# A change to a kernel

A Trainium2 kernel in raw Bass. Each change is traced through the code before it is run; then its result is given, and at the end why.

## The inputs

From the reference program:

~~~python
D_MODEL = 1024
BATCH = 1
SEQ = 1024
DEPTH = 2
DEC_BATCH = 8
DEC_SEQ = 1
PAST_LEN = 4096
PAGE_SIZE = 128
N_EVEN = (DEPTH + 1) // 2
N_ODD = DEPTH // 2
MIX_W = D_MODEL
A_W = MIX_W // 2
B_W = MIX_W - A_W
H_B = 8
HD_B = B_W // H_B
CONV_A_W = 3
Q_BLOCK = 128
E_IN = 3 * A_W + 3 * B_W + H_B
C_W = MIX_W // 2
H_C = 4
DK_C = C_W // H_C
CHUNK = 128
P_W = MIX_W - C_W
POOL_WINDOWS = (2, 4, 8, 16)
POOL_G = P_W // len(POOL_WINDOWS)
POOL_PREV = max(POOL_WINDOWS) - 1
O_IN = 4 * C_W + 2 * H_C + P_W
D_FF = ((8 * D_MODEL // 3 + 127) // 128) * 128
FFN_CONV_W = 3
EPS = 1e-6
kernel_name = 'hybrid_conv_fox_mlstm_pool_step'
~~~

The reference program's inputs, by name, type and shape:

~~~text
x_prompt: float32 [1, 1024, 1024]
x_sample: float32 [8, 1, 1024]
cache_k: float32 [1, 320, 128, 8, 64]
cache_v: float32 [1, 320, 128, 8, 64]
cache_logf: float32 [1, 320, 128, 8]
state_conv_a: float32 [1, 8, 2, 512]
state_mlstm_c: float32 [1, 8, 4, 128, 128]
state_mlstm_n: float32 [1, 8, 4, 128]
state_mlstm_m: float32 [1, 8, 4]
state_pool: float32 [1, 8, 15, 512]
state_ffn_conv: float32 [2, 8, 2, 2816]
page_table: int32 [8, 32]
norm_mix: float32 [2, 1024]
norm_ffn: float32 [2, 1024]
norm_final: float32 [1024]
w_in_even: float32 [1, 1024, 3080]
b_forget_even: float32 [1, 8]
conv_a: float32 [1, 3, 512]
w_out_even: float32 [1, 1024, 1024]
w_in_odd: float32 [1, 1024, 2568]
b_igate_odd: float32 [1, 4]
b_fgate_odd: float32 [1, 4]
w_pool_odd: float32 [1, 4, 128, 128]
pool_scale_odd: float32 [1, 512]
w_out_odd: float32 [1, 1024, 1024]
w_up: float32 [2, 1024, 5632]
ffn_conv_w: float32 [2, 3, 2816]
ffn_conv_b: float32 [2, 2816]
w_down: float32 [2, 2816, 1024]
~~~

## The kernel

This version passes the check below. Parts that the changes do not touch are left out, as marked.

~~~python
from contextlib import ExitStack
import numpy as np
import concourse.bass as bass
from concourse import mybir
F32 = mybir.dt.float32
F32R = mybir.dt.float32r
I32 = mybir.dt.int32
ALU = mybir.AluOpType
ACT = mybir.ActivationFunctionType
AX = mybir.AxisListType
RMAX = bass.bass_isa.ReduceOp.max
P = 128
D = 1024
ND = D // P
TP = 1024
NB = TP // P
B = 8
T = TP + B
BANKS = 3
TC = T // BANKS
PAGES = 32
PG = 4
GROUPS = B * PAGES // PG
HB, HD = 8, 64
HC, DK = 4, 128
NW = 4
# ... lines 27 to 29 left out
SLOTS = 3
# ... lines 31 to 48 left out
CVW = 2 + T + 6
# ... lines 50 to 57 left out
T_N0, T_GE, T_IE = 0, 1, 2
# ... lines 59 to 103 left out
ORDER = attention_order()
ROUNDS = []
for _k in range(HB * NB):
    ROUNDS.append((ROUNDS[-1] if ROUNDS else 0) + BLOCKS[_k % NB] // 4 + 1)
PT_ROUNDS = ROUNDS[-1]
# ... lines 109 to 120 stand in the diff
        eng.wait_ge(sem, value)
class Own:
    def __init__(self, eng, sem):
        self.eng, self.sem, self.n = eng, sem, 0
# ... lines 125 to 133 left out
def trunk(nc, a, o):
    with ExitStack() as ctx:
        E = ctx.enter_context
        def sb(name, shape, dt=F32):
            return E(nc.sbuf_tensor(name, shape, dt))
        def sem(name):
            return E(nc.semaphore(name))
        XT = sb("XT", [P, ND, T])
        with nc.sbuf_tensor("HF", [P, 2, ND * T], F32) as HF:
# ... lines 143 to 149 left out
        with nc.sbuf_tensor("KT", [P, NW, T], F32) as KT:
            pass
        KLO = sb("KLO", [P, NW, T], F32R)
        with nc.sbuf_tensor("QT", [P, NW, T], F32) as QT:
            pass
        with nc.sbuf_tensor("QLO", [P, NW, T], F32R) as QLO:
# ... lines 156 to 158 left out
        SCR = sb("SCR", [P, B, PAGES, HB])
        QB = sb("QB", [P, 2, NW * P])
        with nc.sbuf_tensor("GA", [HB, T], F32) as GA:
            pass
        FHI = sb("FHI", [HB, T], F32R)
        with nc.sbuf_tensor("GB", [HB, T], F32) as GB:
# ... lines 165 to 179 left out
        MX = sb("MX", [P, B, HB])
        MXA = sb("MXA", [P, B, HB])
        RSS = MX
# ... lines 183 to 193 left out
        with nc.sbuf_tensor("PW", [P, NW, P], F32) as PW:
            pass
        KTMP = sb("KTMP", [P, 2, PAGES, HB])
        SBC = sb("SBC", [P, HC, 3, B])
        G = [E(nc.psum_tensor(f"G{s}", [P, BANKS, 512], F32)) for s in range(2)]
        M0 = E(nc.psum_tensor("M0", [P, 512], F32))
        M1 = E(nc.psum_tensor("M1", [P, 512], F32))
        XF = XT[:].rearrange("p c t -> p (c t)")
        KF = KT[:].rearrange("p c t -> p (c t)")
        VF = VTOK[:].rearrange("p c t -> p (c t)")
        GF = [g[:].rearrange("p a b -> p (a b)") for g in G]
# ... lines 205 to 213 stand in the diff
        LG = VF[:, 0:2048].rearrange("p (s q h) -> p s q h", s=2, h=HB)
        LT = VF[:, 2048:4096].rearrange("p (s h g) -> p s h g", s=2, h=HB)
        TMP = [XT[:, 4], XT[:, 5]]
        CVX = XF[:, 6 * T:6 * T + CVW]
        NEGF = [XT[:, 4, 0:TP], XT[:, 7, 0:TP]]
        SC = [XT[:, 5], XT[:, 6]]
        PTS = [WRAW[:, 0], WRAW[:, 1]]
# ... lines 221 to 228 stand in the diff
        HR = [VF[:, 0:T], VF[:, T:2 * T]]
        PX = XF[:, 0:PXW]
        PD = [XF[:, PXW:2 * PXW], XF[:, 2 * PXW:3 * PXW]]
        SX = XF[:, 3 * PXW:3 * PXW + B * 16].rearrange("p (b r) -> p b r", r=16)
        PZ = [XT[:, 6], XT[:, 7]]
        C0 = HF[:, 0, 0:HC * B * DK].rearrange("p (s e) -> p s e", e=DK)
        VB = HF[:, 1, 0:B * 512].rearrange("p (b f) -> p b f", b=B)
        AROW, MROW = GA[0:HC, 0:TP], GB[0:HC, 0:TP]
        TROW = SCR[:].rearrange("p b g h -> p (b g h)")[0:HC, 0:T]
        MAXROW = TROW[:, 0:TP]
        SPOOL = SCR[:].rearrange("p b g h -> p (b g h)")[:, 1548:1548 + NW * B * PREV].rearrange(
# ... lines 240 to 251 left out
        def by3(x):
            return x.rearrange("p (b t) -> p b t", b=BANKS)
# ... lines 254 to 256 left out
        par_in = sem("par_in")
        pages_in = sem("pages_in")
        fpar_in = sem("fpar_in")
        loaded = sem("loaded")
        qrow_sbuf = sem("qrow_sbuf")
# ... lines 262 to 277 stand in the diff
        fout_ready = sem("fout_ready")
        outs = sem("outs")
        fpb_ready = sem("fpb_ready")
# ... lines 281 to 319 left out
        ssum = sem("ssum")
        qk_new = sem("qk_new")
# ... lines 322 to 328 left out
        back_lo = sem("back_lo")
        back_lo_dve = sem("back_lo_dve")
# ... lines 331 to 361 left out
        back_hi = sem("back_hi")
# ... lines 363 to 366 left out
        sshift = sem("sshift")
        sprob = sem("sprob")
# ... lines 369 to 384 left out
        kd_mul = sem("kd_mul")
        k_mul = sem("k_mul")
        k_added = sem("k_added")
        cvx_zero = sem("cvx_zero")
        smax_ready = sem("smax_ready")
        smax_all = sem("smax_all")
# ... lines 391 to 396 left out
        def _(sp):
            sp.dma_start(XT[:, :, 0:TP], a["xp"]).then_inc(x_in, 16)
            sp.dma_start(XT[:, :, TP:T], a["xs"]).then_inc(x_in, 16)
            sp.dma_start(CON[:], a["con"]).then_inc(par_in, 16)
            sp.dma_start(PT[:], a["pt"]).then_inc(pages_in, 16)
            sp.dma_start(GWR[:], a["gw"]).then_inc(par_in, 16)
            sp.dma_start(PRM[:], a["prm"]).then_inc(par_in, 16)
            sp.dma_start(SELC[:], a["selc"]).then_inc(par_in, 16)
            sp.dma_start(FPRM[:], a["fprm"][0]).then_inc(fpar_in, 16)
            def bcast_row(t, row):
                return t[bass.ds(row, 1), :].to_broadcast([P, NW * P])
            def pages_of(g):
                return nc.values_load_multi_w_load_instructions(
                    PT[0:1, g * PG:(g + 1) * PG], engines=(mybir.EngineType.SP,), min_val=0,
                    max_val=a["ck"].shape[0] - 1,
# ... lines 412 to 449 stand in the diff
            sp.dma_start(XT[:, :, 0:TP], a["xp"]).then_inc(x_in, 16)
            sp.dma_start(XT[:, :, TP:T], a["xs"]).then_inc(x_in, 16)
            sp.wait_ge(fout_ready, NF)
# ... lines 453 to 455 left out
            sp.wait_ge(h_raw, 3 * BANKS * ND)
# ... lines 457 to 463 left out
            sp.wait_ge(tile_done, T_P[3] + 1)
            sp.dma_start(C0, a["c0"]).then_inc(c0_in, 16)
            for b in range(B):
                sp.dma_start(VB[:, b], bcast_row(o["v_scr"], b)).then_inc(vb_in, 16)
# ... lines 468 to 476 left out
            sp.wait_ge(cst_ready, HC * NB)
# ... lines 478 to 492 left out
        def _(pe):
# ... lines 494 to 499 left out
            def unit(u, t, free, lo):
                slot = u % SLOTS
                pe.wait_ge(w_lo, lo)
                wait(pe, tile_free[t % 2], free)
# ... lines 504 to 506 left out
                mm.then_inc(tile_done, 1)
            def plain_unit(u, t):
                unit(u, t, t // 2, u + 1)
            def norm(n):
                t = T_N[n]
                pe.wait_ge(sq_summed, (n + 1) * (ND - 1))
                wait(pe, tile_free[t % 2], t // 2)
                for b in range(BANKS):
                    pe.matmul(psum_tile(t)[:, b], ones, third(ACC, b), start=True, stop=True
                              ).then_inc(tile_done if b == BANKS - 1 else sq_psum, 1)
# ... lines 517 to 521 left out
            def normed_tiles(n, tiles):
# ... lines 523 to 525 left out
                for b in range(BANKS):
                    for k in range(ND):
                        pe.wait_ge((h_lo_dve, h_lo_pool)[k % 2], (n * BANKS + b) * (ND // 2) + k // 2 + 1)
                        for t, out, weights, _ in tiles:
# ... lines 530 to 533 left out
                            if b == BANKS - 1 and k == ND - 1:
                                mm.then_inc(tile_done, 1)
            def first_tiles(order, tiles):
                for t, _, _, ready in tiles:
                    pe.wait_ge(*ready)
                    pe.wait_ge(tile_free[t % 2], t // 2)
                for n, (k, waits) in enumerate(order):
                    for done, value in waits:
                        pe.wait_ge(done, value)
                    for t, out, weights, _ in tiles:
                        mm = passes(out, *weights(k), HHI[:, k], HLO[:, k], n == 0, n == ND - 1)
                        if n == ND - 1:
                            mm.then_inc(tile_done, 1)
            def values_turned(j, layer):
                t = (T_IE if layer == 0 else T_IO) + 8 + j
                pe.wait_ge(tile_free[t % 2], freed(t))
                for r in range(2):
                    n = (layer * NW + j) * 2 + r
                    wait(pe, vt_sbuf, n)
# ... lines 553 to 556 left out
            def forgets_turned(r):
# ... lines 558 to 560 left out
                wait(pe, lt_sbuf, r)
# ... lines 562 to 564 left out
            def forgets_summed(r):
# ... lines 566 to 568 left out
                wait(pe, bias_sbuf, r)
# ... lines 570 to 576 left out
            pe.wait_ge(par_in, 16 * PAR_LOADS)
            norm(0)
            normed_tiles(0, [gate_tile(0, T_GE), unit_tile(U_IE, T_IE)])
            for u in range(24):
# ... lines 581 to 586 left out
                if u == 4:
                    pe.wait_ge(lt_sbuf, 4)
                    for s in range(2):
                        pe.wait_ge(tile_free[s], freed(T_IE + 2 + s))
                    for j in range(NW):
                        mm = pe.transpose(M0[0:B, j * P:(j + 1) * P], QT[:, j, TP:T], ident)
# ... lines 593 to 595 left out
                    values_turned(u - 9, 0)
            def values(g):
                b, p0 = g // 8, (g % 8) * PG
                if g == 0:
# ... lines 600 to 609 stand in the diff
                pe.wait_ge(v_masked, b + 1)
                for c in range(NW):
                    mm = pe.matmul(M0[:, 64 + b * NW + c:65 + b * NW + c], VM[b % 2][:, c * P:(c + 1) * P],
                                   ones[:, 0:1], start=True, stop=True)
# ... lines 614 to 628 left out
            def sample_sums():
                pe.wait_ge(ssum, 1)
                pe.wait_ge(qk_new, 1)
# ... lines 632 to 638 left out
            def turns(h, qb, k):
                pe.wait_ge(p_ready, k + 1)
                for r in range(qb // 4 + 1):
                    n = rounds[0]
                    wait(pe, pt_sbuf, n - 1)
# ... lines 644 to 648 left out
            def results(h, qb, k, batch=None):
                pe.wait_ge(pt_sbuf, ROUNDS[k])
                wait(pe, o_sbuf, k)
# ... lines 652 to 662 left out
            for x, item in enumerate(ORDER):
                wait(pe, s_free[x % 2], x // 2)
# ... lines 665 to 675 left out
                else:
# ... lines 677 to 682 left out
                    pe.wait_ge(o_sbuf, (2 * j + 2) * NB)
# ... lines 684 to 689 left out
                k = item[1] * NB + item[2]
                for g in range(VALUES[k - 1] if k else 0, VALUES[k]):
                    values(g)
                if len(late) == 2:
                    results(*late.pop(0), BATCH_SUMMED.get(k))
                late.append((item[1], BLOCKS[item[2]], k))
# ... lines 696 to 703 stand in the diff
            def mlp(layer):
                tb, ub = T_F[layer], U_F[layer]
                norm(2 * layer + 1)
                def down(t, u, plus, hid):
                    pe.wait_ge(hid_lo, hid)
                    for m in range(ND):
                        tt = t + m
                        pe.wait_ge(tile_free[tt % 2], plus(tt // 2))
                        for jj in range(2):
                            slot = (u + jj) % SLOTS
                            mm = passes(psum_tile(tt), WHI[:, slot, m * P:(m + 1) * P], WLO[:, slot, m * P:(m + 1) * P],
                                        HIDH[:, jj], HIDL[:, jj], jj == 0, jj == 1)
                        mm.then_inc(tile_done, 1)
# ... lines 717 to 730 left out
            for u in range(20):
# ... lines 732 to 748 left out
                if u == 15:
                    pe.wait_ge(vrow_sbuf, 1)
                    pe.wait_ge(srows_ready, 1)
                    for h in range(HC):
                        mm = pe.matmul(M0[:, h * 3 * B:(h + 1) * 3 * B], ident[0:HC, h:h + 1].to_broadcast([HC, P]),
                                       SROWS[:].rearrange("p k b -> p (k b)")[:, 0:3 * B], start=True, stop=True)
                    mm.then_inc(srows_psum, 1)
# ... lines 756 to 762 stand in the diff
                            mm = pe.matmul(psum_tile(t)[:, c], PW[:, g], PZ[g % 2][:, c * TC:(c + 1) * TC],
                                           start=True, stop=True)
                        mm.then_inc(tile_done, 1)
            def sample_results(b):
# ... lines 767 to 771 left out
                for h in range(HC):
                    mm = pe.matmul(M0[:, 192 + h * B + b:193 + h * B + b], C0[:, b * HC + h], QT[:, h, TP + b:TP + b + 1],
# ... lines 774 to 778 left out
            def chunk_in(i):
                ch, h = divmod(i, HC)
                cols = slice(ch * P, (ch + 1) * P)
                wait(pe, xa_sbuf, i - 1)
# ... lines 783 to 787 left out
                pe.transpose(x[:, 3 * P:4 * P], KT[:, h, cols], ident).then_inc(xa_psum, 1)
            def chunk_out(i):
# ... lines 790 to 793 left out
                wait(pe, cst_ready, i - 3)
                wait(pe, hc_ready, i - 1)
                wait(pe, cst_ready, i - 1)
# ... lines 797 to 812 left out
            pe.wait_ge(hc_ready, HC * NB)
            pe.wait_ge(cst_ready, HC * NB)
# ... lines 815 to 822 left out
        def _(act):
            own = Own(act, own_act)
            A = nc.scalar.activation
            def load(u):
                if u < U_END:
                    wait(act, w_lo, u - SLOTS + 1)
# ... lines 829 to 833 left out
            def high(u):
                if u < U_END:
                    act.wait_ge(w_loaded[u % SLOTS], 16 * (u // SLOTS + 1))
                    if u >= SLOTS:
                        act.wait_ge(tile_done, last_tile(u - SLOTS) + 1)
# ... lines 839 to 843 left out
            def evacuate(out, t, func=ACT.Copy, rows=P, **kw):
                act.wait_ge(tile_done, t + 1)
# ... lines 846 to 855 left out
            def norm(n, halves=True):
# ... lines 857 to 859 left out
                for b in range(BANKS):
                    if b < BANKS - 1:
                        act.wait_ge(sq_psum, n * (BANKS - 1) + b + 1)
                    else:
                        act.wait_ge(tile_done, t + 1)
                    A(third(RSTD, b), psum_tile(t)[:, b], ACT.Sqrt, bias=PRM[:, O_EPS:O_EPS + 1], scale=1.0 / D
                      ).then_inc(tile_free[t % 2] if b == BANKS - 1 else std_ready, 1)
                if halves:
                    for b in range(BANKS):
                        for c in range(ND):
                            act.wait_ge(h_raw, (n * BANKS + b) * ND + c + 1)
# ... lines 871 to 881 left out
            act.wait_ge(par_in, 16 * PAR_LOADS)
# ... lines 883 to 891 left out
            def forgets_summed(r):
                half, hq = r // 2, r % 2
                act.wait_ge(bias_psum, r + 1)
                A(SCR[:, half * 4:half * 4 + 4, :, hq * 4:hq * 4 + 4].rearrange("p b g h -> p h (b g)"),
                  M1[:].rearrange("p (h g) -> p h g", g=P), ACT.Copy).then_inc(bias_sbuf, 1)
            norm(0)
            t = T_GE
            act.wait_ge(tile_done, t + 1)
# ... lines 900 to 908 left out
            for u in range(24):
# ... lines 910 to 912 left out
                elif u < 8:
                    evacuate(KT[:, j], t)
                    act.dma_start(o["k"][j], KT[:, j]).then_inc(act_outs, 16)
# ... lines 916 to 947 left out
            def pair_high(j):
                A(KHI[j][:, 0:TP], KT[:, j, 0:TP], ACT.Copy).then_inc(att_in_hi, 1)
                A(QHI[j][:, 0:TP], QT[:, j, 0:TP], ACT.Copy).then_inc(att_in_hi, 1)
# ... lines 951 to 958 left out
            def turned(h, qb, k):
                for r in range(qb // 4 + 1):
# ... lines 961 to 963 left out
                    wait(act, o_done, k - 1)
                    A(PTS[k % 2][:, r * 512:r * 512 + w], G[n % 2][:, 2, 0:w], ACT.Copy).then_inc(pt_sbuf, 1)
                    rounds[0] = n + 1
            def result(h, qb, k):
                act.wait_ge(rsum_ready, k + 1)
                act.wait_ge(o_done, k + 1)
                if h >= 2 and h % 2 == 0:
                    act.wait_ge(s_done, ORDER.index(("t", h // 2 - 1)) + 1)
                A(OT[:, qb, (h % 2) * HD:(h % 2 + 1) * HD], M0[:, 0:HD], ACT.Copy, scale=FMX[:, 3, k % 4:k % 4 + 1]
                  ).then_inc(o_sbuf, 1)
            def conv_back(j):
                act.wait_ge(a_saved, 16 * NW)
                act.dma_start(QT[:, j, 0:TP], o["a_scr"][j][:, 0:TP]).then_inc(back_in[j], 16)
                act.dma_start(AS[:, j], o["a_scr"][j][:, TP:T]).then_inc(back_in[j], 16)
            def conv_high(j):
                act.wait_ge(back_in[j], 32)
                A(HHI[:, j, 0:TP], QT[:, j, 0:TP], ACT.Copy).then_inc(back_hi, 1)
            late = []
# ... lines 982 to 988 stand in the diff
                    act.wait_ge(s_done, x + 1)
                    A(NEGF[h % 2], GF[x % 2][:, 0:TP], ACT.Copy).then_inc(s_free[x % 2], 1)
                    return
                if item[0] == "s":
                    k = item[1] * NB + item[2]
                    n = (BLOCKS[item[2]] + 1) * P
                    act.wait_ge(sc_ready, k + 1)
                    wait(act, rsum_ready, k - 3)
                    A(SC[k % 2][:, 0:n], SC[k % 2][:, 0:n], ACT.Exp, bias=FMX[:, 1, k % 4:k % 4 + 1],
                      accum_out=FMX[:, 2, k % 4:k % 4 + 1]).then_inc(p_ready, 1)
                    if late:
                        turned(*late[-1])
                    if len(late) == 2:
                        result(*late.pop(0))
                    late.append((item[1], BLOCKS[item[2]], k))
                    return
                j = item[1]
                if x == len(ORDER) - 1:
                    turned(*late[1])
                    conv_back(j)
# ... lines 1009 to 1015 stand in the diff
                act.wait_ge(s_done, x + 1)
                A(HHI[:, NW + j, 0:TP], GF[x % 2][:, 0:TP], ACT.Copy).then_inc(att_hi, 1)
# ... lines 1018 to 1034 stand in the diff
            A(HHI[:, 0:NW, TP:T], AS[:], ACT.Copy).then_inc(back_hi, 1)
            act.wait_ge(o_done, HB * NB)
            act.wait_ge(att_hi, NW)
            load(U_OE + 3)
            load(U_OE + 4)
            def project(u, t, n):
                for m in range(ND):
                    act.wait_ge(tile_done, t + m + 1)
# ... lines 1043 to 1046 left out
            def mlp(layer):
                tb, ub = T_F[layer], U_F[layer]
                norm(2 * layer + 1)
                def gate(jj, t, done, free, conv):
                    act.wait_ge(tile_done, done)
                    wait(act, conv_done, conv)
                    wait(act, fout_ready, conv)
# ... lines 1054 to 1061 left out
                for jj in range(2):
# ... lines 1063 to 1066 left out
                    act.wait_ge(tile_done, t + 2)
# ... lines 1068 to 1071 left out
                def step(i):
                    def used_at(u, done):
                        if isinstance(i, int):
                            act.wait_ge(tile_done, done)
# ... lines 1076 to 1078 left out
                        act.wait_ge(tile_done, done)
# ... lines 1080 to 1101 left out
                act.wait_ge(tile_done, tb + 12 * FI)
# ... lines 1103 to 1107 left out
            act.wait_ge(tile_done, t + 1)
# ... lines 1109 to 1111 left out
            for u in range(20):
# ... lines 1113 to 1142 left out
                if u == 4:
                    act.wait_ge(acol_psum, 1)
                    A(ACOL[:].rearrange("p c h -> p (c h)"), M0[:, 0:NB * HC], ACT.Copy).then_inc(acol_ready, 1)
# ... lines 1146 to 1148 left out
                if u == 5:
                    act.wait_ge(sgate_args, 1)
                    A(SROWS[:, 0:3].rearrange("p k b -> p (k b)"), SROWS[:, 4:7].rearrange("p k b -> p (k b)"),
                      ACT.Exp).then_inc(srows_ready, 1)
# ... lines 1153 to 1164 left out
            def chunk_in(i):
# ... lines 1166 to 1168 left out
                wait(act, kw_ready, i - 1)
                wait(act, hc_ready, i - 3)
# ... lines 1171 to 1176 left out
                A(w[:, 0:P], w[:, 0:P], ACT.Exp, bias=ACOL[:, ch, h:h + 1]).then_inc(w_exp, 1)
# ... lines 1178 to 1182 left out
            for i in range(HC * NB):
                if i >= 1:
                    wait(act, apv_ready, i - HC + 1)
# ... lines 1186 to 1188 left out
                if i in (8, 10, 12, 14):
                    c = i // 2 - 4
                    act.wait_ge(pool_back, 16)
                    A(HHI[:, NW + c], HF[:, 1, (NW + c) * T:(NW + c + 1) * T], ACT.Copy).then_inc(back_hi, 1)
            chunk_out(HC * NB - 1)
            act.wait_ge(hc_ready, HC * NB)
# ... lines 1195 to 1208 left out
        def _(dve):
# ... lines 1210 to 1213 left out
            def add_square(n, c):
# ... lines 1215 to 1217 left out
                TT(ACC, ACC, SQ[c % 2], ALU.add).then_inc(sq_summed, 1)
            def norm(n):
# ... lines 1220 to 1222 left out
                if n == 0:
                    dve.wait_ge(par_in, 16 * PAR_LOADS)
                def inverse(b):
                    if b < BANKS - 1:
                        dve.wait_ge(std_ready, n * (BANKS - 1) + b + 1)
# ... lines 1228 to 1230 left out
                def low(b, c):
                    dve.wait_ge(h_hi, (n * BANKS + b) * ND + c + 1)
# ... lines 1233 to 1236 left out
                if n == 4:
                    for b in range(BANKS):
                        inverse(b)
                    for c in range(ND):
                        STT(out=XT[:, c], in0=XT[:, c], scalar=gain(c), in1=RSTD, op0=ALU.mult, op1=ALU.mult
                            ).then_inc(y_ready, 1)
                    return
                for b in range(BANKS):
                    inverse(b)
                    for c in range(ND):
                        if c >= 4:
                            dve.wait_ge((h_lo_dve, h_lo_pool)[c % 2], (n * BANKS + b) * (ND // 2) + (c - 4) // 2 + 1)
                        STT(out=third(HN[c % 4], b), in0=third(XT[:, c], b), scalar=gain(c), in1=third(RSTD, b),
                            op0=ALU.mult, op1=ALU.mult).then_inc(h_raw, 1)
# ... lines 1251 to 1257 stand in the diff
                    if g % 8 == 0:
                        dve.wait_ge(qb_loaded, 16 * (b + 1))
# ... lines 1260 to 1278 stand in the diff
                nc.vector.tensor_reduce(KTMP[:, (g // 8) % 2, at:at + 2].rearrange("p g h -> p (g h)"),
                                        pages.rearrange("p g (h d) -> p (g h) d", d=HD),
                                        AX.X, ALU.add).then_inc(summed, 1)
            norm(0)
            dve.wait_ge(logf_in, 32)
            nc.vector.tensor_reduce(TOT[:], LG.rearrange("p s q h -> p s h q"), AX.X, ALU.add).then_inc(tot_ready, 1)
            dve.wait_ge(logsig_in, 1)
            STT(out=GA[:], in0=GA[:], scalar=0.0, in1=GB[:], op0=ALU.min, op1=ALU.subtract).then_inc(logf_ready, 1)
            dve.wait_ge(logf_ready, 1)
            nc.vector.tensor_tensor_scan(GB[:, 0:TP], ones[0:HB, 0:1].to_broadcast([HB, TP]), GA[:, 0:TP], 0.0,
                                         ALU.mult, ALU.subtract).then_inc(fcum_ready, 1)
# ... lines 1290 to 1299 left out
            for u in range(24):
# ... lines 1301 to 1304 left out
                if u >= 12 and kind == 1:
# ... lines 1306 to 1312 left out
                    dve.wait_ge(tile_done, t + 1)
# ... lines 1314 to 1322 left out
                if u >= 12 and kind == 2:
                    dve.wait_ge(tile_done, t + 1)
# ... lines 1325 to 1330 left out
            def inverse(k):
                dve.wait_ge(p_ready, k + 1)
                wait(dve, o_sbuf, k - 3)
                nc.vector.reciprocal(FMX[:, 3, k % 4:k % 4 + 1], FMX[:, 2, k % 4:k % 4 + 1]).then_inc(rsum_ready, 1)
            def attend(x):
                h, step = ORDER[x][1:]
                k, n = h * NB + step, (BLOCKS[step] + 1) * P
                if step == 0:
                    xn = ORDER.index(("n", h))
                    dve.wait_ge(s_free[xn % 2], xn // 2 + 1)
                if k >= 2:
                    dve.wait_ge(pt_psum, ROUNDS[k - 2])
                dve.wait_ge(s_done, x + 1)
                nc.vector.tensor_tensor_reduce(SC[k % 2][:, 0:n], GF[x % 2][:, 0:n], NEGF[h % 2][:, 0:n], 1.0,
                                               -3.0e38, ALU.add, ALU.max, FMX[:, 0, k % 4:k % 4 + 1]
                                               ).then_inc(s_free[x % 2], 1)
                dve.wait_ge(s_free[x % 2], x // 2 + 1)
                TS(FMX[:, 1, k % 4:k % 4 + 1], FMX[:, 0, k % 4:k % 4 + 1], -1.0, None, ALU.mult).then_inc(sc_ready, 1)
                if k:
                    inverse(k - 1)
                return h, step, k
            dve.wait_ge(act_outs, 16 * (NW + 1))
            dve.wait_ge(att_in_hi, 1)
            TT(FLO[:, 0:TP], GB[:, 0:TP], FHI[:, 0:TP].bitcast(F32), ALU.subtract).then_inc(att_in_lo, 1)
# ... lines 1355 to 1374 stand in the diff
                dve.wait_ge(fin_psum, 1)
                dve.wait_ge(v_summed, B)
                for par in range(2):
                    r = slice(64 * par, 64 * par + 64)
                    by_b = lambda v: v.rearrange("p b (c two) -> p c b two", two=2)[:, :, :, par]
                    own.link(nc.vector.tensor_copy(c4(2)[r], by_b(MXA[r])))
                    own.link(nc.vector.tensor_copy(c4(3)[r], by_b(M1[r, 64:128].rearrange("p (b h) -> p b h", b=B))))
                dve.wait_ge(o_sbuf, HB * NB)
                own.link(nc.vector.tensor_copy(c4(8), M0[:, 64:64 + NW * B].rearrange("p (b c) -> p c b", b=B)))
                own.link(nc.vector.tensor_copy(SM[:, 9], M1[:, 160:192]))
                own.link(TT(SM[:, 1], M1[:, 128:160], SM[:, 9], ALU.subtract))
                own.link(TT(SM[:, 9], SM[:, 1], SM[:, 2], ALU.max))
                own.link(TT(SM[:, 4], SM[:, 2], SM[:, 9], ALU.subtract))
                TT(SM[:, 5], SM[:, 1], SM[:, 9], ALU.subtract).then_inc(fin_args, 1)
            def sample_attention():
# ... lines 1390 to 1396 left out
                TT(SM[:, 10], SM[:, 8], SM[:, 9], ALU.mult).then_inc(fin_att, 1)
                dve.wait_ge(fin_att, 1)
                dve.wait_ge(fin_hi, 1)
                TT(HLO[:, NW:ND, TP:T], c4(10), HHI[:, NW:ND, TP:T].bitcast(F32), ALU.subtract).then_inc(sfeat, 1)
            def masked(b):
                if b == 0:
                    dve.wait_ge(vmask_ready, 1)
                wait(dve, v_summed, b - 1)
                dve.wait_ge(v_used, 8 * (b + 1))
                heads = VMASK[:].rearrange("p (h a) -> p h a", a=1).to_broadcast([P, HB, HD])
# ... lines 1407 to 1416 stand in the diff
                        pair_low((h + 1) // 2)
                    continue
                j = item[1]
                if x == len(ORDER) - 1:
                    inverse(HB * NB - 1)
# ... lines 1422 to 1428 stand in the diff
                    sample_attention()
                dve.wait_ge(att_hi, j + 1)
                TT(HLO[:, NW + j, 0:TP], GF[x % 2][:, 0:TP], HHI[:, NW + j, 0:TP].bitcast(F32), ALU.subtract
                   ).then_inc(s_free[x % 2], 1)
            def add_tile(t, m, n):
                free(TT(by3(XT[:, m]), by3(XT[:, m]), psum_tile(t + m), ALU.add), t + m)
                if n and m >= 2:
                    add_square(n, m - 1)
            def residual(t, loads, n):
                dve.wait_ge(x_in, loads)
                for m in range(ND):
                    dve.wait_ge(tile_done, t + m + 1)
                    add_tile(t, m, n)
            residual(T_OE, 64, 1)
            def mlp(layer):
                tb, n0 = T_F[layer], layer * NF
                norm(2 * layer + 1)
                def up(jj, t, gate_free, fpb, up_done, silu, hid):
# ... lines 1447 to 1453 left out
                    dve.wait_ge(tile_done, up_done)
                    wait(dve, hid_lo, hid)
                    free(TT(by3(HR[jj]), psum_tile(t + 1), by3(CC[jj]), ALU.mult), t + 1)
                def down(t, done, n=None):
                    for m in range(ND):
                        dve.wait_ge(tile_done, done(m))
# ... lines 1460 to 1471 left out
                for jj in range(2):
                    dve.wait_ge(hid_hi, n0 + NF - 1 + jj)
                    TT(HIDL[:, jj], HR[jj], HIDH[:, jj].bitcast(F32), ALU.subtract).then_inc(hid_lo, 1)
# ... lines 1475 to 1482 left out
            TT(AROW, AROW, BROW, ALU.subtract).then_inc(arow_ready, 1)
# ... lines 1484 to 1492 left out
            TS(SROWS[:, 6], SROWS[:, 3], -1.0, None, ALU.mult).then_inc(sgate_args, 1)
# ... lines 1494 to 1502 left out
            TT(hb(2), hb(1), QT[:, :, TP:T], ALU.mult).then_inc(qn_ready, 1)
            for g, win in enumerate(WINS):
                t = T_P[g]
                if g >= 2:
                    dve.wait_ge(tile_done, T_PM[g - 2] + 1)
# ... lines 1508 to 1524 left out
            def chunk_in(i):
                ch, h = divmod(i, HC)
                x, w, e = XA[i % 2], XW[i % 2], XE[i % 4]
                wait(dve, y_psum, i - 1)
# ... lines 1529 to 1535 left out
                TS(w[:, 3 * P:4 * P], x[:, 3 * P:4 * P], WG[:, i % 2:i % 2 + 1], None, ALU.mult).then_inc(kw_ready, 1)
            def chunk_out(i):
# ... lines 1538 to 1540 left out
                STT(out=CST[:, h], in0=CST[:, h], scalar=e[:, P - 1:P], in1=y[:, 2 * P:3 * P + 1], op0=ALU.mult,
                    op1=ALU.add).then_inc(cst_ready, 1)
                own.link(TT(e[:, 2 * P:3 * P], e[:, 2 * P:3 * P], e[:, P:2 * P], ALU.max))
                own.link(nc.vector.reciprocal(e[:, 2 * P:3 * P], e[:, 2 * P:3 * P]))
                TT(HCT[:, h, ch * P:(ch + 1) * P], y[:, 0:P], e[:, 2 * P:3 * P], ALU.mult).then_inc(hc_ready, 1)
            def sample_results():
# ... lines 1547 to 1552 left out
                TT(HCT[:, :, TP:T], hb(3), hb(4), ALU.mult).then_inc(hcs_ready, 1)
            dve.wait_ge(tile_done, T_PM[3] + 1)
# ... lines 1555 to 1565 left out
            dve.wait_ge(hc_ready, HC * NB)
            dve.wait_ge(c_new, B)
            for c in range(NW):
                TT(HCT[:, c], HCT[:, c], XT[:, c], ALU.mult).then_inc(hc_gated, 1)
                if c % 2:
                    dve.wait_ge(hc_gated, c)
                    dve.wait_ge(hc_hi, c)
                    TT(HLO[:, c - 1], HCT[:, c - 1], HHI[:, c - 1].bitcast(F32), ALU.subtract).then_inc(hc_lo, 1)
# ... lines 1574 to 1577 left out
        def _(pool):
            TT = nc.gpsimd.tensor_tensor
            def low(u, value=None):
                if u < U_END or value is not None:
                    pool.wait_ge(w_hi, u + 1 if value is None else value)
                    s = u % SLOTS
                    TT(WLO[:, s], WRAW[:, s], WHI[:, s].bitcast(F32), ALU.subtract).then_inc(w_lo, 1)
            def norm(n):
                for b in range(BANKS):
                    for c in range(1, ND, 2):
                        pool.wait_ge(h_hi, (n * BANKS + b) * ND + c + 1)
# ... lines 1589 to 1597 left out
            pool.wait_ge(par_in, 16 * PAR_LOADS)
            own.link(TT(VMASK[:], ident[:, 0:HB], ident[:, VB_ROWS + HB:VB_ROWS + 2 * HB], ALU.add))
            for j in range(2, PG):
                at = j * (VB_ROWS + HB)
                ins = TT(VMASK[:], VMASK[:], ident[:, at:at + HB], ALU.add)
                if j < PG - 1:
# ... lines 1604 to 1607 left out
            TT(GWL[:], GWR[:], GWH[:].bitcast(F32), ALU.subtract).then_inc(gw_lo, 1)
            for u in range(SLOTS):
                low(u)
            norm(0)
# ... lines 1612 to 1621 stand in the diff
                for g in range(key, key + K_PLAN.get(u, 0)):
                    key_products(g)
                key += K_PLAN.get(u, 0)
                low(U_IE + u + SLOTS)
            for g in range(GROUPS - K_LATE, GROUPS):
                key_products(g)
            pool.wait_ge(smax_ready, 1)
# ... lines 1629 to 1635 stand in the diff
            pool.wait_ge(back_hi, NW + 1)
            TT(HLO[:, 0:NW, TP:T], AS[:], HHI[:, 0:NW, TP:T].bitcast(F32), ALU.subtract).then_inc(back_lo, 1)
            for m in range(ND):
                low(U_OE + m + SLOTS)
            def mlp(layer):
# ... lines 1641 to 1643 left out
                pool.wait_ge(tile_done, T_N[2 * layer + 1] + 1)
# ... lines 1645 to 1651 left out
                def params(i, silu):
                    wait(pool, silu_done, silu)
                    wait(pool, fout_ready, silu)
# ... lines 1655 to 1665 left out
                def hidden(jj, hi):
                    pool.wait_ge(hid_hi, hi)
                    TT(HIDL[:, jj], HR[jj], HIDH[:, jj].bitcast(F32), ALU.subtract).then_inc(hid_lo, 1)
# ... lines 1669 to 1716 left out
            for b in range(B):
# ... lines 1718 to 1721 left out
                TT(old, old, new, ALU.add).then_inc(c_new, 1)
            for c in range(NW):
                pool.wait_ge(back_hi, NW + 2 + c)
                TT(HLO[:, NW + c], HF[:, 1, (NW + c) * T:(NW + c + 1) * T], HHI[:, NW + c].bitcast(F32), ALU.subtract
                   ).then_inc(back_lo, 1)
            for c in (1, 3):
                pool.wait_ge(hc_gated, c + 1)
                pool.wait_ge(hc_hi, c + 1)
                TT(HLO[:, c], HCT[:, c], HHI[:, c].bitcast(F32), ALU.subtract).then_inc(hc_lo_pool, 1)
# ... lines 1731 to 1799 left out
def kernel(**inputs):
# ... lines 1801 to 1828 left out
    kp, ks = tokens(g["k"])
# ... lines 1830 to 1848 left out
~~~

## The check

Each version is built for the chip and then run in the instruction-level simulator with its race detector on. The run must end, and the outputs must be finite and agree with the reference within bounds. A version can fail by a data race, a semaphore race, a deadlock, NaN or inf, wrong values, a read of memory that it has not written, or a refusal by the build. The simulator fills memory that was never written with NaN and refuses most reads of bytes that still belong to an earlier tile.

## Change 1, to the kernel above

~~~diff
--- before.py
+++ after.py
@@ -109,12 +109,17 @@
 PAR_LOADS = 4
 ACT_OUTS = 8
 KD = 2
+KSLOTS = 4
+VSLOTS = 5
 VB_ROWS = P // PG
-K_PLAN = {u: (4 if u < 9 else 3) for u in range(5, 24)}
+K_PLAN = {u: 3 if u < 12 else (3, 0, 2)[(u - 12) % 3] for u in range(5, 24)}
 K_LATE = GROUPS - sum(K_PLAN.values())
 EARLY = K_LATE + 1
-VALUES = [max(0, -(-(_k + 1 - EARLY) * GROUPS // (HB * NB - EARLY))) for _k in range(HB * NB)]
-BATCH_MASKED = {min(_k for _k in range(HB * NB) if VALUES[_k] >= 8 * (_b + 1)) + 1: _b for _b in range(B - 1)}
+K_FIRST = GROUPS - K_LATE
+V_FIRST = EARLY + 2
+V_STEP = 2
+VALUES = [min(GROUPS, max(0, (_k + 1 - V_FIRST) * V_STEP)) for _k in range(HB * NB)]
+BATCH_MASKED = {min(_k for _k in range(HB * NB) if VALUES[_k] >= 8 * (_b + 1)): _b for _b in range(B - 1)}
 BATCH_SUMMED = {_k + 1: _b for _k, _b in BATCH_MASKED.items()}
 def wait(eng, sem, value):
     if not isinstance(value, int) or value > 0:
@@ -205,9 +210,14 @@
         ident = CON[:, C_ID]
         ones = CON[:, C_ONE]
         RING = XF[:, 0:2 * PG * 512].rearrange("p (s g f) -> p s g f", s=2, g=PG)
-        KDS = [RING[:, s, 0:KD] for s in range(2)]
-        KPS = [RING[:, s, KD:PG] for s in range(2)] + [
-            XF[:, 6 * T + CVW:6 * T + CVW + (PG - KD) * 512].rearrange("p (g f) -> p g f", f=512)]
+        def pages_at(x, at, n):
+            return x[:, at:at + n * 512].rearrange("p (g f) -> p g f", f=512)
+        def key_pages(g):
+            if g < K_FIRST:
+                return RING[:, g % 2, 0:KD], (RING[:, g % 3, KD:PG] if g % 3 < 2
+                                              else pages_at(XF, 6 * T + CVW, PG - KD))
+            return (pages_at(XF, g % KSLOTS * KD * 512, KD),
+                    pages_at(HF[:, 0], g % KSLOTS * (PG - KD) * 512, PG - KD))
         SQ = [KT[:, 0], KT[:, 1]]
         ACC, RSTD = KT[:, 2], KT[:, 3]
         HN = [QT[:, c] for c in range(4)]
@@ -221,8 +231,8 @@
         OT = WRAW[:, 2].rearrange("p (q f) -> p q f", f=P)
         KHI = [HHI[:, NW + j] for j in range(NW)]
         QHI = [HLO[:, NW + j] for j in range(NW)]
-        VSLOT = [RING[:, 0], RING[:, 1]] + [
-            HF[:, 1, s * PG * 512:(s + 1) * PG * 512].rearrange("p (g f) -> p g f", g=PG) for s in range(2)]
+        VSLOT = [pages_at(x, at, PG) for x, at in ((HF[:, 1], 0), (HF[:, 1], PG * 512), (XF, 0), (XF, PG * 512),
+                                                   (HF[:, 0], 2 * T))]
         VM = [QB[:, 0], QB[:, 1]]
         CV = [KF[:, 0:CVW], KF[:, CVW:2 * CVW]]
         CC = [KF[:, 2 * CVW:2 * CVW + T], VF[:, 2 * T:3 * T]]
@@ -262,16 +272,14 @@
         row_dram = sem("row_dram")
         qb_loaded = sem("qb_loaded")
         h_raw = sem("h_raw")
-        kd_loaded = [sem(f"kd_loaded{s}") for s in range(2)]
+        k_loaded = [sem(f"k_loaded{s}") for s in range(KSLOTS)]
         kd_red = sem("kd_red")
-        kp_loaded = [sem(f"kp_loaded{s}") for s in range(3)]
         kp_red = sem("kp_red")
-        v_loaded = [sem(f"v_loaded{s}") for s in range(4)]
+        v_loaded = [sem(f"v_loaded{s}") for s in range(VSLOTS)]
         tile_done = sem("tile_done")
         v_used = sem("v_used")
         v_masked = sem("v_masked")
         vmask_ready = sem("vmask_ready")
-        pw_in = sem("pw_in")
         q_psum = sem("q_psum")
         p_ready = sem("p_ready")
         pt_psum = sem("pt_psum")
@@ -412,38 +420,57 @@
                     skip_runtime_bounds_check_because="the DMA that takes it checks it against the cache's bounds")[1]
             def page_in(cache, page, dst, loaded):
                 sp.dma_start(dst, cache[bass.ds(page, 1)].rearrange("a p f -> (a p) f")).then_inc(loaded, 16)
+            def keys_in(g):
+                pages = pages_of(g)
+                kd, kp = key_pages(g)
+                if g < K_FIRST:
+                    wait(sp, kd_red, g - 1)
+                elif g < K_FIRST + KSLOTS:
+                    sp.wait_ge(kd_red, min(g - 1, K_FIRST))
+                    sp.wait_ge(kp_red, min(g - 1, K_FIRST))
+                else:
+                    sp.wait_ge(kd_red, g - KSLOTS + 1)
+                for j in range(KD):
+                    page_in(a["ck"], pages[j], kd[:, j], k_loaded[g % KSLOTS])
+                if g < K_FIRST:
+                    wait(sp, kp_red, g - 2)
+                elif g < K_FIRST + KSLOTS:
+                    sp.wait_ge(tile_done, T_IE + 24)
+                else:
+                    sp.wait_ge(kp_red, g - KSLOTS + 1)
+                for j in range(KD, PG):
+                    page_in(a["ck"], pages[j], kp[:, j - KD], k_loaded[g % KSLOTS])
+            sp.wait_ge(h_raw, BANKS * ND)
+            sp.wait_ge(pages_in, 16)
+            for g in range(2):
+                keys_in(g)
             sp.wait_ge(qrow_sbuf, 1)
             sp.dma_start(o["q_scr"], SROW[:]).then_inc(row_dram, 16)
             sp.wait_ge(row_dram, 16)
             sp.dma_start(QB[:, 0], bcast_row(o["q_scr"], 0)).then_inc(qb_loaded, 16)
-            sp.wait_ge(h_raw, BANKS * ND)
-            sp.wait_ge(pages_in, 16)
-            for g in range(GROUPS):
-                if g % 8 == 3 and g // 8 + 1 < B:
+            for g in range(2, GROUPS):
+                keys_in(g)
+                if g % 8 == 5 and g // 8 + 1 < B:
                     b = g // 8 + 1
+                    wait(sp, kd_red, 8 * (b - 1))
+                    wait(sp, kp_red, 8 * (b - 1))
                     sp.wait_ge(qb_loaded, b * 16)
                     sp.dma_start(QB[:, b % 2], bcast_row(o["q_scr"], b)).then_inc(qb_loaded, 16)
-                pages = pages_of(g)
-                wait(sp, kd_red, g - 1)
-                for j in range(KD):
-                    page_in(a["ck"], pages[j], KDS[g % 2][:, j], kd_loaded[g % 2])
-                wait(sp, kp_red, g - 2)
-                for j in range(KD, PG):
-                    page_in(a["ck"], pages[j], KPS[g % 3][:, j - KD], kp_loaded[g % 3])
             for g in range(GROUPS):
                 pages = pages_of(g)
                 if g < 2:
-                    sp.wait_ge(kd_red, GROUPS - 1 + g)
+                    sp.wait_ge(tile_done, T_IE + 24)
+                elif g < 4:
+                    sp.wait_ge(kd_red, GROUPS - 2 * (3 - g))
+                elif g < 5:
                     sp.wait_ge(kp_red, GROUPS)
-                elif g == 2:
-                    sp.wait_ge(tile_done, T_IE + 24)
-                elif g > 3:
-                    sp.wait_ge(v_used, g - 3)
+                else:
+                    sp.wait_ge(v_used, g - VSLOTS + 1)
                 for j in range(PG):
-                    page_in(a["cv"], pages[j], VSLOT[g % 4][:, j], v_loaded[g % 4])
-                if g == 3:
+                    page_in(a["cv"], pages[j], VSLOT[g % VSLOTS][:, j], v_loaded[g % VSLOTS])
+                if g == 4:
                     sp.wait_ge(k_added, B)
-                    sp.dma_start(PW[:], a["pw"]).then_inc(pw_in, 16)
+                    sp.dma_start(PW[:], a["pw"]).then_inc(par_in, 16)
             sp.wait_ge(v_used, GROUPS)
             sp.wait_ge(p_ready, HB * NB)
             sp.wait_ge(pt_psum, PT_ROUNDS)
@@ -600,10 +627,10 @@
                     pe.wait_ge(sprob, 1)
                 if g % 8 == 0:
                     wait(pe, v_masked, b)
-                pe.wait_ge(v_loaded[g % 4], 16 * PG * (g // 4 + 1))
+                pe.wait_ge(v_loaded[g % VSLOTS], 16 * PG * (g // VSLOTS + 1))
                 weights = SCR[:, b, p0:p0 + PG].rearrange("p g h -> p (g h)")
                 for j in range(PG):
-                    mm = pe.matmul(M1[j * VB_ROWS:(j + 1) * VB_ROWS, :], weights, VSLOT[g % 4][:, j],
+                    mm = pe.matmul(M1[j * VB_ROWS:(j + 1) * VB_ROWS, :], weights, VSLOT[g % VSLOTS][:, j],
                                    start=g % 8 == 0, stop=g % 8 == 7)
                 mm.then_inc(v_used, 1)
             def value_sum(b):
@@ -696,8 +723,8 @@
             pe.wait_ge(sfeat, 1)
             for s in range(2):
                 pe.wait_ge(s_free[s], (len(ORDER) + 1 - s) // 2)
-            first_tiles([(4, []), (5, []), (6, []), (7, []), (1, [(back_lo, NW // 2 + 1), (back_lo_dve, 1)]),
-                         (2, [(back_lo_dve, 2)]), (0, []), (3, [])],
+            first_tiles([(4, []), (5, []), (6, []), (7, []), (0, [(back_lo, NW // 2 + 1), (back_lo_dve, 1)]),
+                         (1, [(back_lo_dve, 2)]), (2, []), (3, [])],
                         [unit_tile(U_OE + m, T_OE + m) for m in range(2)])
             for m in range(2, ND):
                 plain_unit(U_OE + m, T_OE + m)
@@ -756,7 +783,7 @@
                 if u >= 17:
                     for g in ([u - 17] if u < 19 else [2, 3]):
                         t = T_PM[g]
-                        pe.wait_ge(pw_in, 16)
+                        pe.wait_ge(par_in, 16 * (PAR_LOADS + 1))
                         pe.wait_ge(pz_ready, g + 1)
                         pe.wait_ge(tile_free[t % 2], t // 2)
                         for c in range(BANKS):
@@ -982,7 +1009,7 @@
             def attend(x):
                 item = ORDER[x]
                 if item == ("s", HB - 1, 4):
-                    conv_high(2)
+                    conv_high(1)
                 if item[0] == "n":
                     h = item[1]
                     wait(act, sc_ready, NB * (h - 1))
@@ -1009,7 +1036,7 @@
                     result(*late[0])
                     result(*late[1])
                     act.wait_ge(v_summed, B)
-                    conv_high(0)
+                    conv_high(2)
                     act.wait_ge(fin_args, 1)
                     A(SM[:, 6:8].rearrange("p k f -> p (k f)"), SM[:, 4:6].rearrange("p k f -> p (k f)"), ACT.Exp
                       ).then_inc(fin_exp, 1)
@@ -1018,17 +1045,17 @@
                 if x < len(ORDER) - 1:
                     conv_back(j)
                 if j == 2:
-                    conv_high(1)
+                    conv_high(0)
             act.wait_ge(a_saved, 16 * NW)
-            for x in range(1 + EARLY):
+            for x, item in enumerate(ORDER):
                 attend(x)
-            act.wait_ge(sshift, 1)
-            flat = SCR[:].rearrange("p b g h -> p (b g h)")
-            A(flat, flat, ACT.Exp).then_inc(sprob, 1)
-            for j in range(1, NW):
-                pair_high(j)
-            for x in range(1 + EARLY, len(ORDER)):
-                attend(x)
+                if item[0] == "s":
+                    if item[1] % 2 and item[2] == 0 and item[1] + 1 < HB:
+                        pair_high((item[1] + 1) // 2)
+                    if item[1] * NB + item[2] == EARLY:
+                        act.wait_ge(sshift, 1)
+                        flat = SCR[:].rearrange("p b g h -> p (b g h)")
+                        A(flat, flat, ACT.Exp).then_inc(sprob, 1)
             act.wait_ge(fin_att, 1)
             A(HHI[:, NW:ND, TP:T], SM[:, 10].rearrange("p (c b) -> p c b", c=NW), ACT.Copy).then_inc(fin_hi, 1)
             conv_high(NW - 1)
@@ -1251,7 +1278,7 @@
                         if c % 2:
                             low(b, c - 1)
             def key_group(g):
-                b, slot = g // 8, g % 2
+                b = g // 8
                 if g < GROUPS:
                     if g == 0:
                         dve.wait_ge(bias_sbuf, 4)
@@ -1260,19 +1287,19 @@
                         wait(dve, kd_mul, g)
                         nc.vector.tensor_copy(M1[:], QB[:, b % 2]).then_inc(q_psum, 1)
                         dve.wait_ge(q_psum, b + 1)
-                    dve.wait_ge(kd_loaded[slot], 16 * KD * (g // 2 + 1))
-                    ring = KDS[slot]
+                    dve.wait_ge(k_loaded[g % KSLOTS], 16 * PG * (g // KSLOTS + 1))
+                    ring = key_pages(g)[0]
                     TT(ring, ring, M1[:].rearrange("p (a f) -> p a f", a=1).to_broadcast([P, KD, NW * P]), ALU.mult
                        ).then_inc(kd_mul, 1)
                 if g:
-                    key_sums(g - 1, KPS[(g - 1) % 3], KD, k_mul, kp_red)
+                    key_sums(g - 1, key_pages(g - 1)[1], KD, k_mul, kp_red)
                     if g % 8 == 0:
                         dve.wait_ge(kp_red, g)
                         dve.wait_ge(kd_red, g)
                         TT(SCR[:, b - 1], SCR[:, b - 1], KTMP[:, (b - 1) % 2], ALU.add).then_inc(k_added, 1)
                 if g < GROUPS:
                     wait(dve, k_added, b - 1)
-                    key_sums(g, KDS[slot], 0, kd_mul, kd_red)
+                    key_sums(g, ring, 0, kd_mul, kd_red)
             def key_sums(g, pages, p0, multiplied, summed):
                 dve.wait_ge(multiplied, g + 1)
                 at = (g % 8) * PG + p0
@@ -1355,20 +1382,20 @@
             pair_low(0)
             dve.wait_ge(w_lo, U_OE + SLOTS)
             dve.wait_ge(a_saved, 16 * NW)
-            for s in range(EARLY):
-                attend(1 + s)
-                if s < K_LATE:
-                    key_group(GROUPS - K_LATE + s)
-            key_group(GROUPS)
-            dve.wait_ge(k_added, B)
-            nc.vector.tensor_reduce(MX[:], SCR[:].rearrange("p b g h -> p b h g"), AX.X, ALU.max).then_inc(smax_ready, 1)
-            dve.wait_ge(smax_all, 1)
-            TT(SCR[:], SCR[:], MXA[:].rearrange("p b (a h) -> p b a h", a=1).to_broadcast([P, B, PAGES, HB]),
-               ALU.subtract).then_inc(sshift, 1)
             c4 = lambda k: SM[:, k].rearrange("p (c b) -> p c b", c=NW)
-            TT(c4(0), QT[:, :, TP:T], KT[:, :, TP:T], ALU.mult).then_inc(qk_new, 1)
-            dve.wait_ge(sprob, 1)
-            nc.vector.tensor_reduce(RSS[:], SCR[:].rearrange("p b g h -> p b h g"), AX.X, ALU.add).then_inc(ssum, 1)
+            def sample_max():
+                key_group(GROUPS)
+                dve.wait_ge(k_added, B)
+                nc.vector.tensor_reduce(MX[:], SCR[:].rearrange("p b g h -> p b h g"), AX.X, ALU.max
+                                        ).then_inc(smax_ready, 1)
+            def sample_shift():
+                dve.wait_ge(smax_all, 1)
+                TT(SCR[:], SCR[:], MXA[:].rearrange("p b (a h) -> p b a h", a=1).to_broadcast([P, B, PAGES, HB]),
+                   ALU.subtract).then_inc(sshift, 1)
+                TT(c4(0), QT[:, :, TP:T], KT[:, :, TP:T], ALU.mult).then_inc(qk_new, 1)
+            def sample_norm():
+                dve.wait_ge(sprob, 1)
+                nc.vector.tensor_reduce(RSS[:], SCR[:].rearrange("p b g h -> p b h g"), AX.X, ALU.add).then_inc(ssum, 1)
             def sample_weights():
                 dve.wait_ge(smax_all, 1)
                 dve.wait_ge(vts_ready, NW)
@@ -1407,10 +1434,18 @@
                 TT(VM[b % 2].rearrange("p (h d) -> p h d", d=HD), M1[:].rearrange("p (h d) -> p h d", d=HD), heads,
                    ALU.mult).then_inc(v_masked, 1)
             for x, item in enumerate(ORDER):
-                if item[0] == "n" or x <= EARLY:
+                if item[0] == "n":
                     continue
                 if item[0] == "s":
                     h, step, k = attend(x)
+                    if k < K_LATE:
+                        key_group(K_FIRST + k)
+                    elif k == K_LATE:
+                        sample_max()
+                    elif k == EARLY:
+                        sample_shift()
+                    elif k == V_FIRST:
+                        sample_norm()
                     if k in BATCH_MASKED:
                         masked(BATCH_MASKED[k])
                     if h % 2 and step == 2 and h + 1 < HB:
@@ -1422,7 +1457,7 @@
                     masked(B - 1)
                     sample_weights()
                     dve.wait_ge(v_used, GROUPS)
-                    for n, c in enumerate((1, 2)):
+                    for n, c in enumerate((0, 1)):
                         dve.wait_ge(back_hi, n + 1)
                         TT(HLO[:, c, 0:TP], QT[:, c, 0:TP], HHI[:, c, 0:TP].bitcast(F32), ALU.subtract
                            ).then_inc(back_lo_dve, 1)
@@ -1612,10 +1647,10 @@
             pool.wait_ge(h_raw, BANKS * ND)
             nc.gpsimd.memset(CVX[:, 0:2], 0.0).then_inc(cvx_zero, 1)
             def key_products(g):
-                    b, slot = g // 8, g % 3
+                    b = g // 8
                     pool.wait_ge(qb_loaded, 16 * (b + 1))
-                    pool.wait_ge(kp_loaded[slot], 16 * (PG - KD) * (g // 3 + 1))
-                    ring = KPS[slot]
+                    pool.wait_ge(k_loaded[g % KSLOTS], 16 * PG * (g // KSLOTS + 1))
+                    ring = key_pages(g)[1]
                     TT(ring, ring, QB[:, b % 2:b % 2 + 1, :].to_broadcast([P, PG - KD, NW * P]), ALU.mult).then_inc(k_mul, 1)
             key = 0
             for u in range(24):
@@ -1629,7 +1664,7 @@
             nc.gpsimd.partition_all_reduce(MXA[:].rearrange("p b h -> p (b h)"), MX[:].rearrange("p b h -> p (b h)"),
                                            P, RMAX).then_inc(smax_all, 1)
             pool.wait_ge(v_used, GROUPS)
-            for n, j in enumerate((0, 3)):
+            for n, j in enumerate((2, 3)):
                 pool.wait_ge(back_hi, n + 3)
                 TT(HLO[:, j, 0:TP], QT[:, j, 0:TP], HHI[:, j, 0:TP].bitcast(F32), ALU.subtract
                    ).then_inc(back_lo, 1)
~~~

### Trace

1. The hunks, in order.
- Constants: KSLOTS=4, VSLOTS=5, a new K_PLAN, K_FIRST, V_FIRST, V_STEP, VALUES, and BATCH_MASKED one step earlier.
- Views: `key_pages` replaces KDS/KPS (XF, and HF[:,0] for late groups). VSLOT becomes five slots over HF[:,1], XF and HF[:,0].
- Semaphores: `k_loaded[4]` replaces kd_loaded and kp_loaded, v_loaded has five entries, and pw_in merges into par_in.
- SP: `keys_in`, QB reload at g%8==5, new value-slot waits.
- PE: v_loaded indices, tile order 0,1,2,3, and the par_in wait.
- ACT: conv_high order, pair_high and the SCR exponential moved into the ORDER loop.
- DVE: key_group indexing; sample_max, sample_shift and sample_norm inside the loop; back_lo_dve for columns 0, 1.
- Pool: k_loaded wait, and back_lo for columns 2, 3.

2. Constants. GROUPS=8*32/4=64. u=5..11 gives 21 and u=12..23 gives four times 3+0+2=20, so 41. K_LATE=23, K_FIRST=41, EARLY=24, V_FIRST=26. VALUES[26]=2, VALUES[29]=8, VALUES[57]=64. BATCH_MASKED is {29:0, 33:1, 37:2, ..., 53:6}; BATCH_SUMMED starts at 30.

3. Early key slots. For g=2, kd reuses g=0's bytes, and `wait(sp, kd_red, g - 1)` asks 1. For g=3, kp reuses g=0's bytes and asks kp_red 1. For g=40 they ask 39 and 38; the previous users are 38 and 37. Each count is exact.

4. Does the switch at 41 overwrite live pages? T=1032, CVW=1040.
- g=41 kd takes XF 1024:2048, which was early kp slot 0, last used by g=39. SP asks kd_red 40 and kp_red 40.
- g=42 takes 2048:3072, early kd slot 1 (g=39); kd_red 41 is asked.
- g=43 takes 3072:4096, early kp slot 1 (g=40); `min(g - 1, K_FIRST)`=41 on kp_red covers it.
- g=44 takes 0:1024, kd of g=40; kd_red 41 covers it.
- g=45 takes slot 1 again, after kd_red 42 and kp_red 42.

All are covered.

5. Can those waits hang? kp_red reaches 40 inside key_group(40) and 41 inside key_group(41). The latter needs only group 41 loaded, and SP issues group 41 before asking 41. The kp half of 41 also waits `tile_done, T_IE + 24`, which needs Pool's `low` through u=23. Pool reaches that with groups 0..35, all of early form. There is no cycle on the printed lines; the DVE's own call site in the u loop is left out.

6. Semaphore k_loaded. Each group adds 4*16=64, and the wait is 64*(g//4+1). Could g+4's increments fill g's count? Early, g+4 is issued after kd_red g+3. Late, it is issued after kd_red g+1. At 41..44, kd_red is at least 40, 41, 41, 41 against the needed 38..41. The DVE reduced g only after seeing g's full 64, so Pool's wait for g is already satisfied by g's own increments. The Trainium skill warns that two DMAs in flight on one semaphore can pass early (DMA: Bandwidth & Descriptors); here a wait asks for the whole group, and the next group on that semaphore starts later. Closed.

7. QB. The load for batch b=2 follows keys_in(13) and waits kd_red 8 and kp_red 8. kp_red 8 implies Pool products 0..7 finished, and the DVE copy of batch 0 precedes kd_red 8. Batch 1 is requested after group 5, before group 8 needs it. The first two page groups now precede the q row, but still follow `h_raw` 24 and `pages_in` 16.

8. HF[:,0] pages. Late kp occupies 0:4096; KHI starts at 4*1032=4128. The old normalized columns were read by projection tiles, finished at T_IE+24. No overlap with the attention heads.

9. Does ACT's NEGF[1] (7224:8248) hit the third early kp slot (7232:8256)? Its last user is g=38. For h=1, `wait(act, sc_ready, NB * (h - 1))` is empty. However key_group(40) has g%8==0 and executes `dve.wait_ge(kp_red, g)` with 40, before the DVE prepares att_in_lo. Nothing late uses that slot. SC and NEGF[0] start above 4096, so late kd misses them.

10. Value slots.
- g=0,1 use HF[:,1] 0:4096 after the tiles.
- g=2 uses XF 0:2048, kd slots 0 and 1, last groups 60 and 61; kd_red 62 is asked.
- g=3 asks 64 for groups 62 and 63.
- g=4 uses HF[:,0] 2064:4112 after kp_red 64, below 4128.
- g=5 asks v_used 1, and g=63 asks 59, exactly the user of slot 3.

The PE threshold 64*(g//5+1) matches.

11. DVE sequence. k=0..22 runs groups 41..63, and k=23 runs key_group(64) and the maximum. k=24 shifts after Pool's smax_all. ACT waits sshift after its own k=24 exponential, so DVE attend(24) has what it needs. PE values(0) come at k=26 and wait sprob; sample_norm at k=26 waits sprob as well. `RSS = MX` is rewritten only after Pool's reduction signalled. M1 holds q until group 63, and PE first writes it for values after sprob, which follows all key work.

12. Masking one step earlier. At k=29 the DVE waits v_used 8. PE's step 29 issues values 6 and 7 before its results call. ACT's turn for 28 needs o_done 27, supplied in PE step 28. values(8) at k=30 waits v_masked 1, supplied at k=29. masked(2) at 37 needs v_summed 1, issued at k=30. At 53, VALUES=56 meets v_used 56. Where `sample_sums` is called is left out.

13. Pair conversion. pair_high(1,2,3) follow k=8, 24, 40, and pair_low follows at k=10, 26, 42. At k=24, pair_high(2) precedes the sshift wait. KT and QT of pair j are overwritten by pair_low(j), which waits for pair_high(j)'s att_in_hi, and QT again by conv_back(j), at "t", j. The att_in_hi order is unchanged.

14. Conv columns. The old DVE pair (1,2) shows that "t",2 precedes ("s",7,4). The new back_hi order is therefore 0,1,2,3. The DVE takes 0,1 at counts 1,2, and Pool takes 2,3 at counts 3,4. HHI[1] ends at 2056, below value slot 4's start 2064. Column 2 waits `v_summed, B`. Low writes wait v_used 64. PE waits back_lo 3, dve 1 and dve 2, covering every column. Each conv_back is issued before its conv_high.

15. PW. It overlays KTMP; the load still follows k_added 8. Four initial par_in increments make 64, and PW makes 80. The initial waits are met long before k_added reaches 8. PE asks 80, which only PW can complete.

16. Weighing. No printed line fails. The riskiest new access is value slot 4 in HF[:,0] at 2064, beside conv_high(0) and conv_high(1); it is closed by the 2056 boundary and `act.wait_ge(v_summed, B)` before conv_high(2). The remaining risk lies in unseen call sites. The forecast is a pass.

Verdict before the run: it passes the check (chance of passing: 84 in 100).

### Result

The version passed the check.

## Why change 1 passed

A near version failed with a semaphore race:

~~~text
SemaphoreRace: DVE (I-15793) waits for semaphore $107 qb_loaded >= 16, which can be met by SP (I-123) (incremented it to 16) and also by SP (I-124) (incremented it to 32): on hardware the wait may pass after either.
~~~

From that version to this one (the hunks that bear on the fault; 9 others are left out):

~~~diff
--- before.py
+++ after.py
@@ -447,12 +448,11 @@
             sp.dma_start(o["q_scr"], SROW[:]).then_inc(row_dram, 16)
             sp.wait_ge(row_dram, 16)
-            for b in range(2):
-                sp.dma_start(QB[:, b], bcast_row(o["q_scr"], b)).then_inc(qb_loaded, 16)
+            sp.dma_start(QB[:, 0], bcast_row(o["q_scr"], 0)).then_inc(qb_loaded, 16)
             for g in range(2, GROUPS):
                 keys_in(g)
-                if g % 8 == 5 and 2 <= g // 8 + 1 < B:
+                if g % 8 == 5 and g // 8 + 1 < B:
                     b = g // 8 + 1
-                    sp.wait_ge(kd_red, 8 * (b - 1))
-                    sp.wait_ge(kp_red, 8 * (b - 1))
+                    wait(sp, kd_red, 8 * (b - 1))
+                    wait(sp, kp_red, 8 * (b - 1))
                     sp.wait_ge(qb_loaded, b * 16)
                     sp.dma_start(QB[:, b % 2], bcast_row(o["q_scr"], b)).then_inc(qb_loaded, 16)
~~~

The place that could break most easily is the query-row ring `QB`, whose loads all share `qb_loaded`. In this version SP issues only `sp.dma_start(QB[:, 0], bcast_row(o["q_scr"], 0))` before the loop. After `keys_in(5)` comes `sp.wait_ge(qb_loaded, b * 16)` with b=1, and only then the load of `QB[:, 1]`. Each later load likewise waits for all earlier ones, so DVE's and Pool's `16 * (b + 1)` can be met only by load b.

The near version issued both loads in `for b in range(2)` with nothing between them. Its message says so: DVE I-15793 waits for 16, which SP I-123 or SP I-124 can meet. Its condition `2 <= g // 8 + 1 < B` left b=1 out of the waiting path. The rule is in the message, and the DMA skill page gives the same one: two DMAs in flight on one semaphore can fill each other's count.

Reuse is held too. Load b=2 overwrites `QB[:, 0]` after `kd_red` 8 and `kp_red` 8; `keys_in(13)` has already asked 12 and 11. For b=1 both amounts are 0, and `wait` skips them. Neither wait stops on a later load: SP asks 16 after group 5, and group 8 is the first to need 32.

On a chip. No chip run of this version is shown, and a pass in the simulator leaves that open.

The trace in hindsight. The forecast was right. Step 7 decides it for `QB`, but only in part: it covers overwriting and lateness and leaves out `sp.wait_ge(qb_loaded, b * 16)`, a line that makes each count unambiguous. Step 6 makes that argument for `k_loaded` only.
A false phrase, step 14: "HHI[1] ends at 2056". With T=1032 the row ends at 2064; 2056 is where the `0:TP` write ends. Slot 4 starts at 2064, so they still do not overlap.
Steps 5 and 9 rest on the left-out call sites of `key_group` in the u loop, step 8 on the left-out HHI layout, step 12 leaves `sample_sums` open, and step 14 infers the position of ("t", 2). The pass settles these for the checker.

To carry over. When a change moves or prefetches DMA loads that share one counting semaphore, list for each wait on it the later loads that its count leaves out, and for each of these what holds it until the counted loads have reached their full count, or until every wait for that count has passed; a wait that guards the buffer's reuse may do so.
